# A change to a kernel

A Trainium2 kernel in Tile for eight cores. Each change is traced through the code before it is run; then its result is given, and at the end why.

## The inputs

From the reference program:

~~~python
D_MODEL = 1024
BATCH = 1
SEQ = 1024
DEPTH = 2
GRID_W = 64
CTX_LEN = 256
ROPE_BASE = 10000.0
A_HEADS = 4
A_DQK = D_MODEL // (8 * A_HEADS)
A_DV = 2 * A_DQK
A_WIDTH = A_HEADS * A_DV
A_QK = A_HEADS * 2 * A_DQK
Q_BLOCK = 128
B_HEADS = 4
B_DK = D_MODEL // (4 * B_HEADS)
B_DV = D_MODEL // (4 * B_HEADS)
B_WIDTH = B_HEADS * B_DV
B_QK = B_HEADS * B_DK
RET_CHUNK = 128
RET_LOG_GAMMA = tuple(math.log(1.0 - 2.0 ** (-5 - h)) for h in range(B_HEADS))
C_GROUPS = 4
C_WIDTH = D_MODEL // 4
C_GW = C_WIDTH // C_GROUPS
POOL_WINDOWS = (2, 4, 8, 16)
D_WIDTH = D_MODEL // 4
CONV_K = 31
MIX_WIDTH = A_WIDTH + B_WIDTH + C_WIDTH + D_WIDTH
D_FF = ((8 * D_MODEL + 3 * 256 - 1) // (3 * 256)) * 256
COL_SIZES = (A_QK, A_WIDTH, B_QK, B_WIDTH, A_QK, B_QK, B_WIDTH, B_WIDTH, C_WIDTH, 2 * D_WIDTH)
CTX_COLS = A_QK + A_WIDTH + B_QK + B_WIDTH
IN_COLS = sum(COL_SIZES)
kernel_name = 'hybrid_diffusion_parallel_groups'
_drawn_inputs = setup_float32
def setup_float32(seed: int = 0) -> dict:
    key = jax.random.key(0)
    ks = jax.random.split(key, 28)
    L, D = DEPTH, D_MODEL
    def nrm(k, shape, s):
        return jax.random.normal(k, shape, jnp.float32) * s
    def gain(k, shape):
        return 1.0 + 0.1 * jax.random.normal(k, shape, jnp.float32)
    return {
        'x': nrm(ks[0], (BATCH, SEQ, D), 1.0),
        'c': nrm(ks[1], (BATCH, D), 1.0),
        'ctx': nrm(ks[2], (BATCH, CTX_LEN, D), 1.0),
        'c_ctx': nrm(ks[3], (D,), 1.0),
        'w_ada': nrm(ks[4], (L, D, 6 * D), 0.5 * D ** -0.5),
        'b_ada': nrm(ks[5], (L, 6 * D), 0.02),
        'g_pre_mix': gain(ks[6], (L, D)),
        'g_post_mix': gain(ks[7], (L, D)),
        'g_pre_ffn': gain(ks[8], (L, D)),
        'g_post_ffn': gain(ks[9], (L, D)),
        'w_in': nrm(ks[10], (L, D, IN_COLS), D ** -0.5),
        'w_out': nrm(ks[11], (L, MIX_WIDTH, D), MIX_WIDTH ** -0.5),
        'lam_q1': nrm(ks[12], (L, A_DQK), 0.1),
        'lam_k1': nrm(ks[13], (L, A_DQK), 0.1),
        'lam_q2': nrm(ks[14], (L, A_DQK), 0.1),
        'lam_k2': nrm(ks[15], (L, A_DQK), 0.1),
        'g_subln': gain(ks[16], (L, A_DV)),
        'w_pool': nrm(ks[17], (L, C_GROUPS, C_GW, C_GW), C_GW ** -0.5),
        's_pool': 0.5 + 0.1 * jax.random.normal(ks[18], (L, C_WIDTH), jnp.float32),
        'conv_w': nrm(ks[19], (L, CONV_K, 1, D_WIDTH), CONV_K ** -0.5),
        'conv_b': nrm(ks[20], (L, D_WIDTH), 0.02),
        'conv_ln_g': gain(ks[21], (L, D_WIDTH)),
        'conv_ln_b': nrm(ks[22], (L, D_WIDTH), 0.02),
        'w_conv_out': nrm(ks[23], (L, D_WIDTH, D_WIDTH), D_WIDTH ** -0.5),
        'w_ffn_gate': nrm(ks[24], (L, D, D_FF), D ** -0.5),
        'w_ffn_up': nrm(ks[25], (L, D, D_FF), D ** -0.5),
        'w_ffn_down': nrm(ks[26], (L, D_FF, D), D_FF ** -0.5),
    }
def setup_float32(seed=0):
    import zlib
    import numpy as np
    out = dict(_drawn_inputs(seed))
    spreads = {}
    factors = {'lam_q1': 26.857,
     'lam_k1': 5.361,
     'lam_q2': 8.0,
     'lam_k2': 200.0,
     'conv_b': 8.0,
     'conv_ln_g': 2.724,
     'conv_ln_b': 35.899,
     'g_subln': 3.816,
     's_pool': 3.522}
    for name, (base, spread) in spreads.items():
        noise = np.random.default_rng([zlib.crc32(name.encode()), seed]).standard_normal(out[name].shape)
        drawn = base * np.exp(spread * noise) if base else spread * noise
        out[name] = jnp.asarray(drawn.astype(out[name].dtype))
    for name, factor in factors.items():
        out[name] = (out[name] * factor).astype(out[name].dtype)
    return out
def setup_inputs():
    return {k: jnp.asarray(v).astype(jnp.bfloat16) for k, v in setup_float32(0).items()}
~~~

## The kernel

This version passes the check below. Parts that the changes do not touch are left out, as marked.

~~~python
import math
import numpy as np
import concourse.bass as bass
import concourse.tile as tile
from concourse import mybir
F32 = mybir.dt.float32
BF16 = mybir.dt.bfloat16
ALU = mybir.AluOpType
ACTF = mybir.ActivationFunctionType
AX = mybir.AxisListType
RG = [list(range(8))]
P = 128
KT = 8
# ... lines 14 to 25 left out
def _tables():
# ... lines 27 to 41 left out
    for r in range(8):
# ... lines 43 to 54 left out
        if bwd:
            dt = np.where(m >= cc, np.exp(lg * np.maximum(m - cc, 0)), 0.0)
            dq = np.exp(lg * (128.0 - j))
            we = np.exp(lg * j)
        else:
            dt = np.where(cc >= m, np.exp(lg * np.maximum(cc - m, 0)), 0.0)
            dq = np.exp(lg * (j + 1.0))
            we = np.exp(lg * (127.0 - j))
        f[r, :, F_DT:F_DT + 128] = dt * 0.125 / dq[None]
        f[r, :, F_WE + bwd] = we * 0.125
        f[r, :, F_CD] = math.exp(lg * 128)
# ... lines 66 to 94 left out
def kernel(tc: tile.TileContext, ins: dict, outs: list) -> None:
# ... lines 96 to 107 left out
    with ExitStack() as es:
# ... lines 109 to 111 left out
        wk = es.enter_context(tc.tile_pool(name="wk", bufs=1))
        wp = es.enter_context(tc.tile_pool(name="wp", bufs=8))
        ps = es.enter_context(tc.psum_pool(name="ps", bufs=2))
        def psm(shape, dt=F32):
            return ps.tile(shape, dt, name="m", tag="m", bufs=2)
        def pss(shape, dt=F32):
            return ps.tile(shape, dt, name="s", tag="s", bufs=3)
# ... lines 119 to 153 left out
        for nm_, n in (("g_pre_mix", 8), ("g_post_mix", 8), ("g_pre_ffn", 8), ("g_post_ffn", 8),
                       ("conv_b", 2), ("conv_ln_g", 2), ("conv_ln_b", 2), ("s_pool", 2)):
            VOFF[nm_] = (o, n)
            vlist.append((nm_, o, n))
# ... lines 158 to 184 left out
        def mod_mm(w_ap, n, bo, dst):
            pm = psm([2, 512])
# ... lines 187 to 191 left out
        def small_vecs():
            pv = psm([P, 4, 32], BF16)
            for l in range(2):
                for c_ in range(2):
                    T.transpose(pv[:, 2 * l + c_, 0:31], cw_raw[:, l, 128 * c_:128 * c_ + 128], ident[0:31, 0:31])
            V.tensor_scalar(out=cw[:].rearrange("p l c k -> p (l c) k"), in0=pv[:, :, 0:31], scalar1=0.5, scalar2=None, op0=ALU.mult)
# ... lines 198 to 220 left out
        def load_in(l, j0=0, j1=6, gate=None, split=False):
            res = []
            wi = ins["w_in"][l].rearrange("(k p) c -> p k c", p=P)
            for j in range(j0, j1):
# ... lines 225 to 235 left out
                res.append(ap)
# ... lines 237 to 265 left out
        def load_ada(i, gate=None):
# ... lines 267 to 273 left out
            wa1.append((ap, n, o))
# ... lines 275 to 305 left out
        def mod2_piece(h):
            ap, n, bo = wa1[0]
            if h == 0:
                mbox["pm"] = psm([2, 512])
# ... lines 310 to 328 left out
        def vt_vecs():
            pv = psm([P, 1024], BF16)
            T.transpose(pv[:, 0:16], vrow[:], ident[0:16, 0:16])
            V.tensor_copy(out=vt[:, 0:16], in_=pv[:, 0:16])
        def vt_vecs2():
            pv = psm([P, 1024], BF16)
            T.transpose(pv[:, 0:64], vrow2[:], ident[0:64, 0:64])
            V.tensor_copy(out=vt[:, 16:80], in_=pv[:, 0:64])
# ... lines 337 to 340 left out
        def lam_vecs():
# ... lines 342 to 347 left out
            V.tensor_tensor(out=nlam[:], in0=lsum[:, 1, :], in1=lsum[:, 0, :], op=ALU.subtract)
            for l in range(2):
                li = 0.8 - 0.6 * math.exp(-0.3 * l)
                V.tensor_scalar(out=nlam[:, l:l + 1], in0=nlam[:, l:l + 1], scalar1=-li, scalar2=None, op0=ALU.add)
                V.tensor_scalar(out=gsub[:, l, :], in0=gsr[:, l, :], scalar1=1.0 - li, scalar2=None, op0=ALU.mult)
        hT = per.tile([P, KT, 160], F32, name="hT")
        pxs = [pss([P, 4, P], BF16) for _ in range(2)]
        for k in range(KT):
            T.transpose(pxs[k // 4][:, k % 4, :], x_sb[:, 128 * k:128 * k + 128], ident[:])
        pc_ = psm([P, KT, TC], BF16)
        for k in range(KT):
            T.transpose(pc_[:, k, :], c_sb[:, 128 * k:128 * k + 128], ident[0:TC, 0:TC])
        for half in range(2):
            V.tensor_copy(out=hT[:, 4 * half:4 * half + 4, 0:TL], in_=pxs[half][:])
        S.copy(out=hT[:, :, TL:160], in_=pc_[:])
        diag_pieces[2]()
        mv = per.tile([P, 2, 48, 2], F32, name="mv")
        def mod_T():
            pm = pss([P, 2, 16])
            for v in range(2):
                T.transpose(pm[:, v, :], mall0[:, v, :], identf[0:16, 0:16])
                V.tensor_copy(out=mv[:, 0, 0:16, v], in_=pm[:, v, :])
        amod = per.tile([P, 2, 2, KT, 2], F32, name="amod")
        gmod = per.tile([P, 2, 2, KT, 2], F32, name="gmod")
        def mk_a(l, which):
            cvec = mv[:, l, 8 + 24 * which:16 + 24 * which, :]
            V.tensor_scalar(out=amod[:, l, which], in0=cvec, scalar1=1.0, scalar2=None, op0=ALU.add)
            g_ = vcol(("g_pre_mix", "g_pre_ffn")[which], l, 0, 8).unsqueeze(2).to_broadcast([P, KT, 2])
            V.tensor_tensor(out=amod[:, l, which], in0=amod[:, l, which], in1=g_, op=ALU.mult)
        def mk_g(l, which):
            gv = mv[:, l, 16 + 24 * which:24 + 24 * which, :]
            g_ = vcol(("g_post_mix", "g_post_ffn")[which], l, 0, 8).unsqueeze(2).to_broadcast([P, KT, 2])
            V.tensor_tensor(out=gmod[:, l, which], in0=gv, in1=g_, op=ALU.mult)
        def mv_prep0():
            pm1 = pss([P, 2, 32])
            for v in range(2):
                T.transpose(pm1[:, v, :], mch0[:, v, :], identf[0:32, 0:32])
            V.tensor_copy(out=mv[:, 0, 16:48, :].rearrange("p m v -> p v m"), in_=pm1[:])
            mk_g(0, 0)
            mk_a(0, 1)
            mk_g(0, 1)
        def mv_prep1():
            pm1 = pss([P, 2, 48])
            for v in range(2):
                T.transpose(pm1[:, v, :], mch1[:, v, :], identf[0:48, 0:48])
                pmr = pm1[:, v, :].rearrange("p (r t) -> p r t", t=6)
                V.tensor_copy(out=mv[:, 1, 0:16, v].rearrange("p (r t) -> p r t", t=2), in_=pmr[:, :, 0:2])
                V.tensor_copy(out=mv[:, 1, 16:48, v].rearrange("p (r t) -> p r t", t=4), in_=pmr[:, :, 2:6])
            mk_a(1, 0)
            mk_g(1, 0)
            mk_a(1, 1)
            mk_g(1, 1)
        nhalf = per.tile([P, 16], F32, name="nhalf")
        V.memset(nhalf[:], -0.5)
        rsts = [per.tile([P, 2], F32, name=f"rst{i}") for i in range(2)]
        for t_ in rsts:
            V.memset(t_[:], 1.0)
        rsi = [0]
        def rstd_parts(sq, n, TT, eps, wc, alloc, slow=False, hot=False):
            pr = alloc([P, 512])
            st_ = rsts[rsi[0] % 2]
            rsi[0] += 1
            wt = []
            def warm(n):
                if not hot:
                    return
                if not wt:
                    wt.append(pss([P, 512]))
                for _ in range(n):
                    T.matmul(wt[0][:], ident[:], bt[:, 0:512], start=True, stop=True)
            rr = wk.tile([P, 2], F32, name="rsr", tag="rsr", bufs=2)
            parts = [(0, 0, TL)] + ([(1, TL, TT)] if TT > TL else [])
            def mm(k):
                for c_, a, b in parts:
# ... lines 422 to 436 stand in the diff
        def norm_mod(l, which, TT, sq=None, mid=None, hot=False):
            pre = sq is not None
            if not pre:
                sq = wk.tile([P, KT, 160], BF16, name="sq", tag="sq", bufs=1)
                for k in range(0, KT, 4):
                    S.activation(out=sq[:, k:k + 4, 0:TT], in_=hT[:, k:k + 4, 0:TT], func=ACTF.Square)
            mm, fin = rstd_s(sq, KT, TT, pre, hot)
            for k in range(KT):
                mm(k)
            r_ = fin()
            if mid:
                mid()
            u = wk.tile([P, KT, 160], BF16, name="u", tag="u", bufs=1)
            tmp = wk.tile([P, KT, 160], F32, name="tmpn", tag="tmpn", bufs=1)
            if TT > TL:
                V.tensor_tensor(out=tmp[:, :, TL:TT], in0=hT[:, :, TL:TT], in1=r_[:, TL:TT].unsqueeze(1).to_broadcast([P, KT, TT - TL]), op=ALU.mult)
                for k4 in (0, 4):
                    tc_ = tmp[:, k4:k4 + 4, TL:TT]
                    G.tensor_tensor(out=tc_, in0=tc_, in1=amod[:, l, which, k4:k4 + 4, 1:2].to_broadcast([P, 4, TT - TL]), op=ALU.mult)
                    G.tensor_tensor(out=u[:, k4:k4 + 4, TL:TT], in0=tc_,
                                    in1=mv[:, l, 24 * which + k4:24 * which + k4 + 4, 1:2].to_broadcast([P, 4, TT - TL]), op=ALU.add)
            for k in range(0, KT, 2):
                V.tensor_tensor(out=tmp[:, k:k + 2, 0:TL], in0=hT[:, k:k + 2, 0:TL],
                                in1=r_[:, 0:TL].unsqueeze(1).to_broadcast([P, 2, TL]), op=ALU.mult)
                S.activation(out=u[:, k, 0:TL], in_=tmp[:, k, 0:TL], func=ACTF.Identity,
                             bias=mv[:, l, 24 * which + k, 0:1], scale=amod[:, l, which, k, 0:1])
                V.tensor_scalar(out=u[:, k + 1, 0:TL], in0=tmp[:, k + 1, 0:TL], scalar1=amod[:, l, which, k + 1, 0:1],
                                scalar2=mv[:, l, 24 * which + k + 1, 0:1], op0=ALU.mult, op1=ALU.add)
            return u
        def post_evac(l, which, TT, bk, m0, n, yg, sq, mm):
            S.activation(out=sq[:, m0:m0 + n, 0:TT], in_=bk[:, 0:n, 0:TT], func=ACTF.Square)
            for i in range(n):
                m = m0 + i
                V.tensor_scalar(out=yg[:, m, 0:TL], in0=bk[:, i, 0:TL], scalar1=gmod[:, l, which, m, 0:1], scalar2=None, op0=ALU.mult)
            if TT > TL:
                V.tensor_tensor(out=yg[:, m0:m0 + n, TL:TT], in0=bk[:, 0:n, TL:TT],
                                in1=gmod[:, l, which, m0:m0 + n, 1:2].to_broadcast([P, n, TT - TL]), op=ALU.mult)
        def post_fin(l, TT, yg, fin, want_sq):
            r_ = fin()
            sq2 = wk.tile([P, KT, 160], BF16, name="sq2", tag="sq", bufs=1) if want_sq else None
            for k in range(0, KT, 2):
                V.tensor_tensor(out=yg[:, k:k + 2, 0:TT], in0=yg[:, k:k + 2, 0:TT],
                                in1=r_.unsqueeze(1).to_broadcast([P, 2, TT]), op=ALU.mult)
                E = G if k == 4 else V
                E.tensor_tensor(out=hT[:, k:k + 2, 0:TT], in0=hT[:, k:k + 2, 0:TT], in1=yg[:, k:k + 2, 0:TT], op=ALU.add)
                if want_sq:
                    S.activation(out=sq2[:, k:k + 2, 0:TT], in_=hT[:, k:k + 2, 0:TT], func=ACTF.Square)
            return sq2
        NQA, NQB, NKA, NKB, NVB, NVA = 0, 64, 128, 192, 256, 320
        recv = per.tile([P, 10, 392], BF16, name="recv")
        G.memset(recv[:, :, 384:385], 1.0)
        kATs = [per.tile([P, 1280], BF16, name=f"kATa{c_}") for c_ in range(2)]
        for c_ in range(2):
            V.memset(kATs[c_][:], 1.0)
        hxp = per.tile([P, 512], BF16, name="hxp")
        G.memset(hxp[:], 0.0)
        qpad = per.tile([P, 5, P], BF16, name="qpad")
        G.memset(qpad[:], 0.0)
        ctr = per.tile([P, 2, P], BF16, name="ctr")
        V.tensor_scalar(out=ctr[:, 0, :], in0=ident[:], scalar1=-1.0 / 256, scalar2=None, op0=ALU.add)
        V.memset(ctr[:, 1, :], -1.0 / 256)
        def rope_evac(src, nb, half, co, si, dst, E):
            d = 2 * half
            xb = wk.tile([P, 256], BF16, name="rxb", tag="rxb", bufs=2)
            S.copy(out=xb[:], in_=src)
            x4 = xb[:].rearrange("p (n h f) -> p n h f", h=2, f=half)
            x3 = xb[:].rearrange("p (n d) -> p n d", d=d)
            sb = bt[:, si:si + d].rearrange("p (h f) -> p h f", h=2)
            t1 = wk.tile([P, 256], BF16, name="rt1", tag="rt1", bufs=2)
            t2 = wk.tile([P, 256], BF16, name="rt2", tag="rt2", bufs=2)
            t2v = t2[:].rearrange("p (n h f) -> p n h f", h=2, f=half)
            E.tensor_tensor(out=t1[:].rearrange("p (n d) -> p n d", d=d), in0=x3, in1=bt[:, co:co + d].unsqueeze(1).to_broadcast([P, nb, d]), op=ALU.mult)
            for h in range(2):
# ... lines 510 to 519 left out
        for l in range(2):
            last = l == 1
            nq = TL if last else 160
# ... lines 523 to 546 left out
            p0, p1 = psm([P, 512]), psm([P, 512])
            lat_chunk(0, p0)
            lat_chunk(1, p1)
            pc = ctx_chunks([0, 1] if last else [0, 1, 2], pss)
            p2 = pss([P, 512])
# ... lines 552 to 554 left out
            rope_evac(p1[:, 0:256], 4, 32, B_COSB, B_SINB, sv[:, :, 0, NKB:NKB + 64], G)
            center(p1[:, 256:512], sv[:, :, 0, NVB:NVB + 64], P, "mv4")
# ... lines 557 to 559 left out
            if last:
# ... lines 561 to 581 left out
            p5 = pss([P, 512])
# ... lines 583 to 587 left out
            p4 = psm([P, 512])
            lat_chunk(4, p4)
            th = wk.tile([P, 256], F32, name="th", tag="c")
            S.activation(out=th[:], in_=p5[:, 0:256], func=ACTF.Tanh, scale=0.5)
            V.scalar_tensor_tensor(out=hp[:, 0:256], in0=th[:], scalar=1.0, in1=p4[:, 256:512], op0=ALU.add, op1=ALU.mult)
            S.copy(out=hp[:, 256:512], in_=p4[:, 0:256])
# ... lines 594 to 597 left out
            if not last:
                pc2 = ctx_chunks([4, 5, 3], psm)
# ... lines 600 to 605 left out
            with tc.collective(replica_groups=RG, shared_outs=[edge[:]], sems=1) as cc:
# ... lines 607 to 609 left out
                if not last:
# ... lines 611 to 613 left out
            def gate_chunk(h):
                if h == 0:
                    gb["p"] = psm([P, 512])
# ... lines 617 to 623 left out
            if last:
# ... lines 625 to 634 left out
            if not last:
# ... lines 636 to 638 left out
            if not last:
                c_halo.append(G.tensor_copy(out=hx[32:64], in_=EC[:, bass.ds((pidg + 7) % 8, 1), :].rearrange("p o f -> p (o f)")))
                c_halo.append(G.tensor_copy(out=hx[64:96], in_=EC[:, bass.ds((pidg + 1) % 8, 1), :].rearrange("p o f -> p (o f)")))
# ... lines 642 to 652 left out
            nqb = 4 if last else 5
            qATm = wk.tile([P, 5, P], BF16, name="qATm", tag="qATm", bufs=1)
            pkc = [pss([P, 10, P], BF16) for _ in range(2)]
# ... lines 656 to 661 left out
            pq_ = psm([P, 8, P], BF16)
# ... lines 663 to 673 left out
            def maxblk(b, hf):
                for c_ in (1, 0):
                    sp = pss([P, 1024])
# ... lines 677 to 681 left out
            def maxctx():
                sp = pss([P, 2, 512])
# ... lines 684 to 688 left out
            def qfin(bl):
                pq = pss([P, 8, P], BF16)
# ... lines 691 to 699 left out
            class Attn:
                def __init__(self, blocks):
                    self.bl, self.nb = blocks, len(blocks)
                def start(self):
                    self.po = psm([P, 2, self.nb, 65])
                    zinit(self.po[:].rearrange("p c b e -> p (c b e)"), 130 * self.nb)
                def exp(self, j, ctx=False):
                    b0, nb = (4, 1) if ctx else (self.bl[0], 2)
                    w = 128 * nb
                    pt = wk.tile([P, 2, 2, 256], BF16, name="pT", tag="pT", bufs=5)
                    sp = pss([P, 2, 512])
                    for i in range(2):
                        kb = 2 * j + i
                        for c_ in range(2):
                            T.matmul(sp[:, c_, w * i:w * i + w], kATs[c_][64 * c_:64 * c_ + 64, 128 * kb:128 * kb + 128],
                                     qAT2[64 * c_:64 * c_ + 64, b0:b0 + nb, :].rearrange("p b t -> p (b t)"), start=True, stop=True)
                    S.activation(out=pt[:, :, :, 0:w], in_=sp[:, :, 0:2 * w].rearrange("p c (i t) -> p c i t", i=2), func=ACTF.Exp, scale=SCL)
                    return pt
                def pv(self, j, pt, ctx=False):
                    for i in range(2):
                        kb = 2 * j + i
                        for c_ in range(2):
                            for n_, b in enumerate([2] if ctx else [0, 1]):
                                T.matmul(self.po[:, c_, b, :], pt[:, c_, i, 128 * n_:128 * n_ + 128], recv[:, kb, NVA:NVA + 65],
                                         start=False, stop=(kb == (1 if ctx else 9)), skip_group_check=True)
# ... lines 725 to 742 left out
                def out2(self):
                    nb, t0, ms = self.nb, self.t0, self.ms
                    ab = wk.tile([P, 3, 64], BF16, name="ab", tag="ab", bufs=2)
                    for b in range(nb):
                        V.scalar_tensor_tensor(out=ab[:, b], in0=t0[:, b], scalar=ms[:, b:b + 1], in1=gsub[:, l, :], op0=ALU.mult, op1=ALU.mult)
                    for j in range(2):
                        b0 = 4 * j + self.bl[0]
                        V.tensor_scalar(out=send2[:, b0:b0 + 2, 0:64], in0=ab[:, 0:2], scalar1=ft[:, F_HM + j:F_HM + j + 1], scalar2=None, op0=ALU.mult)
                        if nb == 3:
                            V.tensor_scalar(out=send2c[:, j:j + 1, 0:64], in0=ab[:, 2:3], scalar1=ft[:, F_HM + j:F_HM + j + 1], scalar2=None, op0=ALU.mult)
            ford = list(range(10))
            bord = [1, 0] + list(range(9, 1, -1))
            NB0 = 2 if last else 0
            def ret_tr(dst, col, b0, b1):
                pt = psm([P, 5, P], BF16)
# ... lines 758 to 763 left out
            def ret_pk():
                pk = pss([P, 16, 64])
                for s_ in range(9):
                    T.matmul(pk[0:64, s_, :], kw[:, 0, ford[s_], :], recv[:, ford[s_], NVB:NVB + 64], start=True, stop=False)
                    T.matmul(pk[0:64, s_, :], kw[:, 1, bord[s_], :], recv[:, bord[s_], NVB:NVB + 64], start=False, stop=True)
                pks = wk.tile([64, 9, 64], F32, name="pks", tag="tmpn")
                S.copy(out=st[:, 0, :], in_=pk[0:64, 0, :])
                S.copy(out=pks[:, 1:9], in_=pk[0:64, 1:9, :])
                return pks
            def ret_scan(pks):
                for i in range(1, 9):
                    G.tensor_scalar(out=pks[:, 0, :], in0=st[:, i - 1, :], scalar1=ft[0:64, F_CD:F_CD + 1], scalar2=None, op0=ALU.mult)
                    G.tensor_tensor(out=st[:, i, :], in0=pks[:, 0, :], in1=pks[:, i, :], op=ALU.add)
            def ret_stm():
                S.activation(out=stm[:, 0, 0:9], in_=st[:, 0:9], func=ACTF.Copy, scale=ft[0:64, F_HM:F_HM + 1])
                G.tensor_scalar(out=stm[:, 1, 0:9], in0=st[:, 0:9], scalar1=ft[0:64, F_HM + 1:F_HM + 2], scalar2=None, op0=ALU.mult)
            def ret_sc(g0, n):
                sp = pss([P, 8, P])
                for i in range(n):
                    T.matmul(sp[:, i, :], kBT[:, g0 + i, :], qBT[:, g0 + i, :], start=True, stop=True)
                V.tensor_tensor(out=scd[:, g0:g0 + n, :], in0=sp[:, 0:n, :], in1=ft[:, F_DT:F_DT + P].unsqueeze(1).to_broadcast([P, n, P]), op=ALU.mult)
            def ret_out():
                nb = 10 - NB0
                yr = pss([P, 16, 64])
                yf = yr[:].rearrange("p a b -> p (a b)")
                zinit(yf[:, 64 * NB0:512], 512 - 64 * NB0)
                zinit(yf[:, 512:640], 128)
                for b in range(NB0, 10):
                    T.matmul(yr[:, b, :], scd[:, b, :], recv[:, b, NVB:NVB + 64], start=False, stop=False, skip_group_check=True)
                for b in range(NB0, 10):
                    ops = [(j, od.index(b) - 1) for j, od in enumerate((ford, bord)) if od.index(b) > 0]
                    for n_, (j, s_) in enumerate(ops):
                        T.matmul(yr[:, b, :], qBT[:, b, :], stm[:, j, s_, :], start=False, stop=(n_ == len(ops) - 1), skip_group_check=True)
                ysq = wk.tile([P, 10, 64], BF16, name="ysq", tag="qATm", bufs=1)
                yms = wk.tile([P, 10], F32, name="yms", tag="yms", bufs=1)
                S.activation(out=ysq[:, NB0:10], in_=yr[:, NB0:10, :], func=ACTF.Square)
                return yr, yms, ysq
            def ret_ms(yms, ysq):
                nb = 10 - NB0
                V.tensor_reduce(out=yms[:, NB0:10], in_=ysq[:, NB0:10], axis=AX.X, op=ALU.add)
                V.tensor_scalar(out=yms[:, NB0:10], in0=yms[:, NB0:10], scalar1=4.0 / 64, scalar2=ft[:, F_EPS:F_EPS + 1], op0=ALU.mult, op1=ALU.add)
                G.tensor_tensor(out=yms[:, NB0:10], in0=yms[:, NB0:10], in1=nhalf[:, 0:nb], op=ALU.pow)
            def ret_out2(yr, yms):
                V.tensor_tensor(out=send2[:, :, 64:128], in0=yr[:, 2:10, :], in1=yms[:, 2:10].unsqueeze(2).to_broadcast([P, 8, 64]), op=ALU.mult)
                if not last:
                    V.tensor_tensor(out=send2c[:, :, 64:128], in0=yr[:, 0:2, :], in1=yms[:, 0:2].unsqueeze(2).to_broadcast([P, 2, 64]), op=ALU.mult)
            yT = wk.tile([P, KT, 160], BF16, name="yT", tag="yT", bufs=1)
            win = wk.tile([P, 2, 256], BF16, name="win", tag="win", bufs=1)
            cbb = wk.tile([P, 2, 160], BF16, name="cbb", tag="cbb", bufs=1)
            xc = wk.tile([P, 2, 160], F32, name="xc", tag="xc", bufs=1)
            sqc = wk.tile([P, 2, 160], BF16, name="sqc", tag="sqc", bufs=1)
            xa = wk.tile([P, 2, 160], F32, name="xa", tag="xa", bufs=1)
            thv = wk.tile([P, 2, 160], F32, name="thv", tag="thv", bufs=1)
            sc = wk.tile([P, 2, 160], BF16, name="sc", tag="scc", bufs=1)
            dT = wk.tile([P, 2, 160], BF16, name="dT", tag="dT", bufs=1)
            box = {}
            def c_win():
                pw = psm([P, 2, 256])
                for c_ in range(2):
                    cs_ = slice(128 * c_, 128 * c_ + 128)
                    T.matmul(pw[:, c_, 16:144], hp[:, cs_], ident[:], start=True, stop=True)
                    T.matmul(pw[:, c_, 0:16], hx[:, cs_], bt[:, B_SEL:B_SEL + 16], start=True, stop=True)
                    T.matmul(pw[:, c_, 144:256], hx[:, cs_], bt[:, B_SEL + 16:B_SEL + 128], start=True, stop=True)
                S.copy(out=win[:], in_=pw[:])
            def c_diag(c_, j0, j1, ctx):
                if c_ == 0 and j0 == 0 and not ctx:
                    box["pcv"] = psm([P, 2, 160])
                pcv = box["pcv"]
                for j in range(j0, j1):
                    if ctx:
                        T.matmul(pcv[:, c_, TL:160], diag[c_][:, j, :],
                                 win[:, c_, 160:256].rearrange("p (b s) -> p b s", b=2)[:, :, 1 + j:17 + j],
                                 start=(j == 0), stop=(j == 30))
                    else:
                        T.matmul(pcv[:, c_, 0:TL], diag[c_][:, j, :], win[:, c_, 1 + j:1 + j + TL], start=(j == 0), stop=(j == 30))
            def c_bias():
                for c_ in range(2):
                    S.activation(out=cbb[:, c_, 0:nq], in_=box["pcv"][:, c_, 0:nq], func=ACTF.Identity, bias=vcol("conv_b", l, c_))
            def c_center():
                pm = psm([P, 2, 160])
                for e in range(2):
                    for c_ in range(2):
                        T.matmul(pm[:, e, 0:nq], ctr[:, 0 if e == c_ else 1, :], cbb[:, c_, 0:nq], start=(c_ == 0), stop=(c_ == 1))
                S.activation(out=sqc[:, :, 0:nq], in_=pm[:, :, 0:nq], func=ACTF.Square)
                S.copy(out=xc[:, :, 0:nq], in_=pm[:, :, 0:nq])
            def c_rstd():
# ... lines 850 to 856 stand in the diff
                for c_ in range(2):
                    S.activation(out=thv[:, c_, 0:nq], in_=xc[:, c_, 0:nq], func=ACTF.Tanh, scale=hlb[:, l, c_:c_ + 1], bias=hlb[:, l, 2 + c_:3 + c_])
                    G.tensor_scalar(out=xa[:, c_, 0:nq], in0=xc[:, c_, 0:nq], scalar1=vcol("conv_ln_g", l, c_), scalar2=vcol("conv_ln_b", l, c_), op0=ALU.mult, op1=ALU.add)
            def c_silu():
                V.scalar_tensor_tensor(out=sc[:, :, 0:nq], in0=thv[:, :, 0:nq], scalar=1.0, in1=xa[:, :, 0:nq], op0=ALU.add, op1=ALU.mult)
            def c_pw2():
                pd = pss([P, 2, 160])
                for e in range(2):
                    for c_ in range(2):
                        T.matmul(pd[:, e, 0:nq], wco[:, l, c_, 128 * e:128 * e + 128], sc[:, c_, 0:nq], start=(c_ == 0), stop=(c_ == 1))
                S.mul(out=yT[:, 6:8, 0:nq], in_=pd[:, :, 0:nq], mul=0.5)
            def p_band():
                pp = psm([P, 2, 160])
                for g in range(4):
                    gs = slice(256 + 64 * g, 320 + 64 * g)
                    o_ = pp[64 * (g % 2):64 * (g % 2) + 64, g // 2, :]
                    b0 = 128 * g
                    T.matmul(o_[:, 0:TL], hp[:, gs], bt[:, B_BC + b0:B_BC + b0 + 128], start=True, stop=False)
                    T.matmul(o_[:, 0:TL], hx[:, gs], bt[:, B_BH + b0:B_BH + b0 + 128], start=False, stop=True)
                    if not last:
                        T.matmul(o_[:, TL:160], hx[:, gs], bt[:, B_BX + 32 * g:B_BX + 32 * g + 32], start=True, stop=True)
                S.copy(out=dT[:, :, 0:nq], in_=pp[:, :, 0:nq])
            def p_mix():
                py = psm([P, 2, 160])
                for t_ in range(2):
                    T.matmul(py[:, t_, 0:nq], wpl[:, l, t_, :], dT[:, t_, 0:nq], start=True, stop=True)
                    S.activation(out=yT[:, 4 + t_, 0:nq], in_=py[:, t_, 0:nq], func=ACTF.Copy, scale=vcol("s_pool", l, t_))
            fill = []
            for c_ in range(2):
                for j0 in range(0, 31, 8):
                    fill.append(lambda c_=c_, j0=j0: c_diag(c_, j0, min(31, j0 + 8), False))
                if not last:
                    fill.append(lambda c_=c_: c_diag(c_, 0, 31, True))
            fill.reverse()
            def fl(n=1):
                for _ in range(n):
                    if fill:
                        fill.pop()()
            A0, A1 = Attn([0, 1] if last else [0, 1, 4]), Attn([2, 3])
            groups = [(2, 8)] if last else [(0, 5), (5, 5)]
            e = 1 if last else 2
            if last:
                maxblk(0, 0)
                ret_tr(kBT, NKB, 0, 5)
                c_win()
                maxblk(0, 1)
                ret_tr(kBT, NKB, 5, 10)
                fl(1)
                maxblk(1, 0)
# ... lines 906 to 911 stand in the diff
                gate_chunk(0)
                maxblk(0, 1)
                gate_chunk(1)
                ret_tr(kBT, NKB, 0, 5)
                maxblk(1, 0)
                gate_fin()
                ret_tr(kBT, NKB, 5, 10)
                c_win()
                maxblk(1, 1)
# ... lines 921 to 989 stand in the diff
                recv2c = per.tile([TC, 8, P], BF16, name="recv2c")
                ro.append(recv2c[:])
            with tc.collective(replica_groups=RG, shared_outs=ro, sems=1) as cc:
                (rs,) = cc.sems
                tot = cc.remote_dma_broadcast_einops(recv2[:], send2[:], remote_sem=rs, rearrange="R p S f -> S p R f")
                if not last:
# ... lines 996 to 1011 stand in the diff
                rr = rv.rearrange("p (h c) f -> p h c f", c=2)
                sl = slice(0, np_)
                V.tensor_tensor(out=yab[sl, 0:256].rearrange("p (h f) -> p h f", f=64), in0=rr[:, :, 0, 0:64], in1=rr[:, :, 1, 0:64], op=ALU.add)
                for c_ in range(2):
                    V.tensor_tensor(out=t1[sl, c_], in0=rr[:, :, c_, 64:128], in1=hf64(gt[:, 256 * c_:256 * c_ + 256]), op=ALU.mult)
# ... lines 1017 to 1028 stand in the diff
            half_proj(2)
            if not last:
                pt = combine(TC, recv2c[:], gatec[:], "yabc")
                S.copy(out=yT[:, 0:4, TL:160], in_=pt[:, :, 0:TC])
            def proj_post(which, kts, lhs, rhs, bks, want_sq, firsts, hot):
                yg = wk.tile([P, KT, 160], F32, name="yg", tag="tmpn", bufs=1)
                sq = wk.tile([P, KT, 160], BF16, name="sq", tag="sq", bufs=1)
                for bk, (m0, n) in zip(bks, mgroups):
                    for i in range(n):
                        for kk_, k in enumerate(kts):
                            T.matmul(bk[:, i, 0:nq], lhs[k][:, 128 * (m0 + i):128 * (m0 + i) + 128], rhs[:, k, 0:nq],
                                     start=(firsts and kk_ == 0), stop=(kk_ == len(kts) - 1), skip_group_check=not firsts)
                    post_evac(l, which, nq, bk, m0, n, yg, sq, None)
                mm, fin = rstd_s(sq, KT, nq, hot=hot)
                for k in range(KT):
                    mm(k)
                return post_fin(l, nq, yg, fin, want_sq)
            sq2 = proj_post(0, (0, 1, 2, 3), w_out, yT, bks, True, False, last)
            if l == 0:
                mod2_piece(0)
                mod2_piece(1)
                mod2_piece(0)
            u2 = norm_mod(l, 1, nq, sq2, hot=last)
            if l == 0:
                mod2_piece(1)
            if l == 0:
                diag, diag_pieces = build_diag(1)
                for f_ in diag_pieces:
                    f_()
            act = wk.tile([P, FT, 160], BF16, name="act", tag="A", bufs=1)
            for f0 in range(0, FT, 3):
                n = min(3, FT - f0)
                pg = pss([P, 2, 512])
                if f0 == 0:
                    for gi in range(2):
                        zinit(pg[:, gi, 0:480], 480)
                    for k in range(KT):
                        for gi, key in enumerate(("g", "u")):
                            for i in range(n):
                                T.matmul(pg[:, gi, 160 * i:160 * i + nq], w_gu[key][i][:, k, :], u2[:, k, 0:nq], start=False, stop=(k == KT - 1), skip_group_check=True)
                else:
                    for gi, key in enumerate(("g", "u")):
                        for i in range(n):
                            for k in range(KT):
                                T.matmul(pg[:, gi, 160 * i:160 * i + nq], w_gu[key][f0 + i][:, k, :], u2[:, k, 0:nq], start=(k == 0), stop=(k == KT - 1))
                sg = wk.tile([P, 3, 160], BF16, name="sg", tag="sg", bufs=2)
                pg4 = pg[:, :, 0:480].rearrange("p a (i t) -> p a i t", i=3)
                S.activation(out=sg[:, 0:n, 0:nq], in_=pg4[:, 0, 0:n, 0:nq], func=ACTF.Silu)
                V.tensor_tensor(out=act[:, f0:f0 + n, 0:nq], in0=sg[:, 0:n, 0:nq], in1=pg4[:, 1, 0:n, 0:nq], op=ALU.mult)
            if l == 0:
                mv_prep1()
            bks = [psm([P, 3, 160]), psm([P, 3, 160]), pss([P, 3, 160])]
            exp_set()
            sq2 = proj_post(1, tuple(range(FT)), w_dn, act, bks, not last, True, not last)
            if not last:
                u = norm_mod(1, 0, 160, sq2, hot=True)
        startup.__exit__(None, None, None)
        hb = wk.tile([P, KT, P], BF16, name="hb", tag="x")
        ot = wk.tile([P, 1024], BF16, name="ot", tag="c")
        oalls = [wk.tile([P, 8, 512], BF16, name="oall", tag="diag", bufs=2) for _ in range(2)]
        for hf in range(2):
            V.tensor_copy(out=hb[:, 4 * hf:4 * hf + 4], in_=hT[:, 4 * hf:4 * hf + 4, 0:TL])
            po = psm([P, 512], BF16)
            for k in range(4):
                T.transpose(po[:, 128 * k:128 * k + 128], hb[:, 4 * hf + k, :], ident[:])
            V.tensor_copy(out=ot[:, 512 * hf:512 * hf + 512], in_=po[:])
        with tc.collective(replica_groups=RG, shared_outs=[oalls[0][:], oalls[1][:]], sems=2) as cc:
            incs = [cc.remote_dma_broadcast_einops(oalls[hf][:], ot[:, 512 * hf:512 * hf + 512], remote_sem=cc.sems[hf], repeat="R p f -> S p R f") for hf in range(2)]
            for hf in range(2):
                cc.wait_inc(cc.sems[hf], incs[hf], acquire=[oalls[hf][:]])
        for hf in range(2):
            nc.sync.dma_start(out=out[0].rearrange("(r p) f -> p r f", p=P)[:, :, 512 * hf:512 * hf + 512], in_=oalls[hf][:])
~~~

## The check

Each version is built for the chip and then run in the instruction-level simulator with its race detector on. The run must end, and the outputs must be finite and agree with the reference within bounds. A version can fail by a data race, a semaphore race, a deadlock, NaN or inf, wrong values, a read of memory that it has not written, or a refusal by the build. The simulator fills memory that was never written with NaN and refuses most reads of bytes that still belong to an earlier tile. Tile gives a tile its slot at its first write; tiles of one tag take their slots in the order in which the code first writes them, while other ready work may be reordered; a deadlock over slots is found when the kernel is built. The race detector takes semaphore waits and drains, with what follows from them, as order. Queue order serves between TensorE's matmuls and transposes, except in the row-tile case below; on another engine it does not order a compute instruction's write after an earlier compute instruction's read, whatever the distance. It also counts as data races, when nothing orders them, two engines on one PSUM bank and 32-partition quadrant, reads included; two matmuls from different row tiles of one tiling mode into one bank and quadrant; and two Pool instructions in which different Q7 cores both read or both write the same 16 partitions, the cores being counted from each operand's start partition. A wait on an engine's compute instruction covers its earlier compute instructions. Most reads of SBUF or PSUM bytes last written under another tensor's name are refused, padding included.

## Change 1, to the kernel above

~~~diff
--- before.py
+++ after.py
@@ -422,15 +422,20 @@
                     T.matmul(pr[0:b - a, c_:c_ + 1], sq[:, k, a:b], wc, start=(k == 0 and c_ == 0), stop=(k == n - 1), skip_group_check=True)
                 if k % 2 == 1 and k < n - 1 and slow:
                     warm(1)
-            def fin():
+            def fin_a():
                 for c_, a, b in parts:
                     V.tensor_scalar(out=st_[0:b - a, c_:c_ + 1], in0=pr[0:b - a, c_:c_ + 1], scalar1=eps, scalar2=None, op0=ALU.add)
                 G.tensor_tensor(out=rr[:, 0:len(parts)], in0=st_[:, 0:len(parts)], in1=nhalf[:, 0:len(parts)], op=ALU.pow)
+            def fin_b():
                 warm(2)
                 for c_, a, b in parts:
                     T.matmul(pr[:, 128 + a:128 + b], rr[0:b - a, c_:c_ + 1].to_broadcast([b - a, P]), identf[0:b - a, 0:b - a], start=True, stop=True)
                 warm(2)
                 return pr[:, 128:128 + TT]
+            def fin():
+                fin_a()
+                return fin_b()
+            fin.a, fin.b = fin_a, fin_b
             return mm, fin
         def rstd_s(sq, n, TT, slow=False, hot=False):
             return rstd_parts(sq, n, TT, 1e-6, ones[:, 0:1], pss, slow, hot)
@@ -850,7 +855,8 @@
                 mm, fin = rstd_parts(sqc, 2, nq, 1e-5, ones4[:, 0:1], psm)
                 mm(0)
                 mm(1)
-                box["fin"] = fin
+                fin.a()
+                box["fin"] = fin.b
             def c_mul():
                 r_ = box["fin"]()
                 V.tensor_tensor(out=xc[:, :, 0:nq], in0=xc[:, :, 0:nq], in1=r_.unsqueeze(1).to_broadcast([P, 2, nq]), op=ALU.mult)
@@ -906,6 +912,7 @@
                 ret_tr(qBT, NQB, 2, 6)
                 fl(1)
                 maxblk(1, 1)
+                ret_scan(ret_pk())
                 fl(2)
             else:
                 maxblk(0, 0)
@@ -921,69 +928,65 @@
                 ret_tr(qBT, NQB, 0, 5)
                 fl(1)
                 maxctx()
+                ret_scan(ret_pk())
                 fl(1)
             qneg(0, 2)
             maxblk(2, 0)
             qfin([0, 1] if last else [0, 1, 4])
             ret_tr(qBT, NQB, 6 if last else 5, 10)
-            fl(e)
+            fl(1)
             maxblk(2, 1)
             pts = [A0.exp(0)]
-            ret_scan(ret_pk())
+            fl(e)
             maxblk(3, 0)
             A0.start()
+            pts.append(A0.exp(1))
             fl(e)
-            pts.append(A0.exp(1))
             A0.pv(0, pts[0])
             maxblk(3, 1)
-            fl(1)
             pts.append(A0.exp(2))
+            fl(e)
+            ret_stm()
             A0.pv(1, pts[1])
-            if l == 0:
-                mv_prep0()
             qneg(2, 2)
             pts.append(A0.exp(3))
+            ret_sc(*groups[0])
             qfin([2, 3])
             pts.append(A0.exp(4))
-            fl(e)
-            ret_stm()
             A0.pv(2, pts[2])
-            ret_sc(*groups[0])
             p0 = A1.exp(0)
+            for g_ in groups[1:]:
+                ret_sc(*g_)
             A0.pv(3, pts[3])
+            p1 = A1.exp(1)
+            A0.pv(4, pts[4])
             if not last:
                 pC = A0.exp(0, True)
-            for g_ in groups[1:]:
-                ret_sc(*g_)
-            p1 = A1.exp(1)
-            fl(99)
-            A0.pv(4, pts[4])
-            if not last:
                 A0.pv(0, pC, True)
             A0.out1()
             p2 = A1.exp(2)
-            c_bias()
-            yr, yms, ysq = ret_out()
+            fl(99)
             A0.out1b()
+            p3_ = A1.exp(3)
             A1.start()
             A1.pv(0, p0)
-            p3_ = A1.exp(3)
-            c_center()
+            p4 = A1.exp(4)
+            yr, yms, ysq = ret_out()
+            c_bias()
+            A1.pv(1, p1)
             ret_ms(yms, ysq)
             A0.out2()
-            A1.pv(1, p1)
-            p4 = A1.exp(4)
-            p_band()
             A1.pv(2, p2)
-            c_rstd()
+            c_center()
             A1.pv(3, p3_)
-            ret_out2(yr, yms)
             A1.pv(4, p4)
             A1.out1()
+            c_rstd()
             A1.out1b()
+            ret_out2(yr, yms)
+            A1.out2()
             c_mul()
-            A1.out2()
-            p_mix()
+            p_band()
             recv2 = wk.tile([P, 8, P], BF16, name="recv2", tag="recv2")
             ro = [recv2[:]]
             if not last:
@@ -996,16 +999,16 @@
                     tot += cc.remote_dma_broadcast_einops(recv2c[:], send2c[:], remote_sem=rs, rearrange="R (S p) b f -> S (b p) R f", sizes={"p": 16})
                 cc.wait_inc(rs, tot, acquire=ro)
             mgroups = [(0, 3), (3, 3), (6, 2)]
-            bks = [psm([P, 3, 160]), psm([P, 3, 160]), pss([P, 3, 160])]
+            bks = []
             def half_proj(g, ks=(4, 5, 6, 7)):
+                if ks[0] == 4:
+                    bks.append((pss if g == 2 else psm)([P, 3, 160]))
                 bk, (m0, n) = bks[g], mgroups[g]
                 if ks[0] == 4:
                     zinit(bk[:, 0:n, :].rearrange("p a b -> p (a b)"), 160 * n)
                 for k in ks:
                     for i in range(n):
                         T.matmul(bk[:, i, 0:nq], w_out[k][:, 128 * (m0 + i):128 * (m0 + i) + 128], yT[:, k, 0:nq], start=False, stop=False, skip_group_check=True)
-            half_proj(0, (4, 5))
-            half_proj(1, (4, 5))
             def combine(np_, rv, gt, tg):
                 yab = wk.tile([P, 512], BF16, name=tg, tag=tg, bufs=1)
                 t1 = wk.tile([P, 2, 4, 64], BF16, name="ct", tag="ct", bufs=1)
@@ -1017,12 +1020,15 @@
                 V.tensor_tensor(out=yab[sl, 256:512].rearrange("p (h f) -> p h f", f=64), in0=t1[sl, 0], in1=t1[sl, 1], op=ALU.add)
                 if np_ == P:
                     c_silu()
+                    p_mix()
                 pt = pss([P, 4, P], BF16)
                 for k in range(4):
                     T.transpose(pt[:, k, 0:np_], yab[sl, 128 * k:128 * k + 128], ident[sl, 0:np_])
                 return pt
             pt = combine(P, recv2[:], gate[:], "yab")
             V.tensor_copy(out=yT[:, 0:4, 0:TL], in_=pt[:, :, 0:TL])
+            half_proj(0, (4, 5))
+            half_proj(1, (4, 5))
             c_pw2()
             half_proj(0, (6, 7))
             half_proj(1, (6, 7))
~~~

### Trace

1. Hunks in order.
- 422: `fin` splits into `fin_a` (V add into `st_`, G pow into `rr`) and `fin_b` (T broadcast matmuls into `pr[:, 128:...]`). `fin` still calls both.
- 850: `c_rstd` runs `fin.a()` and stores `fin.b`. It touches psm `pr`, `st_`, `rr`.
- 906, 921 (head): `ret_scan(ret_pk())` moves earlier in both branches. It touches pss `pk`, `pks` (tag tmpn), `st`.
- 921 (body): the attention, retention and conv order is reshuffled, touching pT (5 slots), tag m (2), tag s (3), `stm`, `scd`, `yr`, `pcv`. `if l == 0: mv_prep0()` is deleted. `p_mix()` leaves this block.
- 996: `bks` becomes an empty list that `half_proj` fills. The two early `half_proj(·, (4, 5))` calls go.
- 1017: `p_mix()` goes into `combine` for `np_ == P`. The two `half_proj(·, (4, 5))` calls follow the `yT[:, 0:4]` copy.

2. The `fin` split. In `c_rstd`, `fin.a()` reads `pr[0:b - a, c_:c_ + 1]` after `mm(0)` and `mm(1)`, which write those columns. `fin.b` then writes columns 128 onward of the same `pr`. `rr` has `bufs=2`, and no other `rstd_parts` call lies between `c_rstd()` and `c_mul()`, so neither `rr` nor `st_` is replaced. Other callers use `fin()`, which returns `fin_b()`'s view. `fin.a, fin.b = ...` sets attributes on a function, which is legal Python. Operands are as before: G sees only SBUF. The split holds.

3. `ret_pk` earlier. It reads `kw` and `recv[:, ·, NVB:NVB + 64]`. The writers of `kw` are in left-out lines, so nothing is claimed about them beyond Tile's tracking of the dependence. `pks` is [64,9,64] F32, 2304 B, under tag tmpn, whose previous tile is `norm_mod`'s `tmp`, last read before the attention part. Next under that tag is `yg` in `proj_post`, after the scan. `st` is written for i = 0..8 before `ret_stm()` reads `st[:, 0:9]`. No suspicion remains here.

4. pT slots, five of them. For l = 0 the creations are pts0..pts4 in slots 0..4, then p0, p1, pC, p2, p3_, p4.
- p0 takes slot 0, after `A0.pv(0)`.
- p1 takes slot 1, after `A0.pv(1)`.
- pC takes slot 2, after `A0.pv(2)`.
- p2 takes slot 3, after `A0.pv(3)`, and p3_ slot 4, after `A0.pv(4)`.
- p4 finds slot 2 free, after `A0.pv(0, pC, True)`. `A1.pv(0, p0)` stands just before `p4 = A1.exp(4)`, so slot 0 is free too.

For l = 1 there is no pC, and p0..p4 take slots 0..4 after pv 0..4. No cycle.

5. Tag m, two slots. `pcv` occupies one from the first `fl` until `c_bias()`.
- The `ret_tr` tiles and `c_win`'s `pw` are short, ending before `A0.start()`.
- `A0.po` takes the other slot until `out1`/`out1b`. Between them `fl`, `ret_sc` and `exp` allocate nothing in m.
- `A1.start()` follows `A0.out1b()`, so A1's `po` has a slot while `pcv` is still held.
- `c_bias()` then frees `pcv`, and `c_center`'s `pm` takes it, evacuated by the Square and the copy.
- `c_rstd`'s `pr` follows `A1.out1()` and lives to `c_mul()`; `p_band`'s `pp` follows that.
- `p_mix`'s `py` is evacuated before `bks[0]` and `bks[1]` are first written.

Does `fl(99)` empty the list before `c_bias()`? For l = 0 there are ten entries; `fl(99)` pops all that remain, and `c_bias` comes later. Closed.

6. Tag s, three slots of two banks. `yr` is held from `ret_out()` to `ret_out2()`; the `exp` tiles are all created before `ret_out()`, p4 included. While `yr` is held nothing else in s is printed, so two slots stay free. Then `c_pw2`'s `pd`, `combine`'s `pt` and `bks[2]` follow in turn. No cycle appears.

7. `ysq` shares tag qATm with one slot. It is first written in `ret_out()`, after `qneg(2, 2)` and `qfin([2, 3])`. Those bodies are left out, but they are the named later steps on q, and `ysq` comes after both. Closed as far as the printed order goes.

8. `half_proj`. The call g = 0, ks (4, 5) appends psm; g = 1 appends psm; calls with (6, 7) append nothing; `half_proj(2)` appends pss. So `bks` gets indices 0, 1, 2 in order, and `zinit` runs once each. `yT[:, 4:6]` comes from `p_mix`, now inside `combine`, before the calls; `yT[:, 6:8]` from `c_pw2` before (6, 7). For l = 0 the `dT` and `py` widths use `nq` = 160, so the context columns are written as well. This one is in order.

9. The deletion of `mv_prep0()`. Question: does any added line call it again? The added lines are `ret_scan`, `fl`, `exp`, `ret_stm`, `ret_sc`, `c_bias`, `p_mix`, `half_proj`; none is `mv_prep0`. The printed calls beside it are only `mv_prep1()`, under `if l == 0` after the FFN loop. What did it write? `mv[:, 0, 16:48, :]` from `mch0`, then `mk_g(0, 0)`, `mk_a(0, 1)`, `mk_g(0, 1)`. These are the only printed writes of `gmod[:, 0, ·]`, `amod[:, 0, 1]` and `mv[:, 0, 16:48]`. `mod_T` writes `mv[:, 0, 0:16]` only; `mv_prep1` writes index 1 only. A left-out line could hold another call, but none is printed and the deleted one carried its own `l == 0` guard.

10. Followed to the reader. At l = 0, `proj_post(0, ...)` calls `post_evac(0, 0, 160, bk, 0, 3, ...)`. Its first iteration, m = 0, is `scalar1=gmod[:, l, which, m, 0:1]`, that is `gmod[:, 0, 0, 0, 0:1]`. No printed instruction has written `gmod` at all by then; its first write is `mk_g(1, 0)` in `mv_prep1`, later in the same layer. The middle trip m = 4 and the last m = 7 read the same unwritten tile, and the context form reads `gmod[:, l, which, m0:m0 + n, 1:2]`. Later `norm_mod(0, 1, ...)` reads `amod[:, 0, 1]` and `mv[:, 0, 24 + k, 0:1]`, equally unwritten. `gmod` has no memset, and no schedule repairs it.

11. Weighing. The slot, order and rstd changes hold on the printed lines. The dropped `mv_prep0()` is certain on every schedule and is met at the first mixer projection of layer 0, as a read of bytes never written. If it were not refused there, the fill would spread NaN through `yg` and `hT`, but the refused read comes first. The forecast is a read of unwritten memory.

Verdict before the run: it reads memory that it has not written, or goes out of bounds (chance of passing: 4 in 100).

### Result

The version read memory that it had not written, or went out of bounds.

~~~text
concourse.bass_interp.WorkerFailure: Worker process crashed during simulation: 2 (exit code 1), 3 (exit code 1), 4 (exit code 1), 5 (exit code 1), 6 (exit code 1), 7 (exit code 1), 8 (exit code 1)
Worker 2 raised RuntimeError: Attempt to read data for sbuf tensor gmod_261 (id: 54) accessed memory that's uninitialized
(The other workers' errors are in this exception's `raised`, and on stderr.)
~~~

## Trying a fix

Steps 9 and 10 found this fault. The message names `gmod_261`, the tile `gmod`, and worker 2's read of it; the reader, likely `post_evac` at layer 0, is not named. A repair must restore the deleted `mv_prep0()` before the layer 0 projection.

~~~diff
--- before.py
+++ after.py
@@ -949,4 +949,6 @@
             ret_stm()
             A0.pv(1, pts[1])
+            if l == 0:
+                mv_prep0()
             qneg(2, 2)
             pts.append(A0.exp(3))
~~~

The call again writes `mv[:, 0, 16:48]`, both layer 0 halves of `gmod` and `amod[:, 0, 1]`, ahead of every printed reader. Its `pm1` takes one of three slots of tag s for two transposes and one copy, while `yr` is not yet live, and it stands between the same neighbours as before. The larger risk is a fault in the reordered attention and retention steps that the refused read hid; none is visible in the printed order. Chance of passing: 87 in 100.

The patched version passed the check.

The run confirms that with layer 0's vectors written again nothing else is refused, so no hidden fault appeared; the patched version was not run on a chip. It cures the fault and reverses only the deletion, keeping the other hunks, none of which was tested alone. By the printed readers, the call could also stand later, as long as it comes before `sq2 = proj_post(0, ...)`. That `post_evac` was the refused reader is still likely, not shown.

## Why change 1 failed

Every slice of an SBUF tile that a VectorE instruction reads needs a write, by a memset or another instruction, before that read; this follows from the check's refusal of bytes never written. Before the change, `if l == 0: mv_prep0()` after `A0.pv(1, pts[1])` supplied those writes ahead of the mixer projection.

A chip would be harmed, by the code alone: the multiplication would use whatever bytes SBUF held, giving wrong layer-0 values. On the chip this is not run.

The trace in hindsight. The forecast was right. Step 9 decided it, by searching the added lines for `mv_prep0` and listing what the call had written; step 10 followed that to the reader. Two statements are wrong, without bearing on the verdict. Step 6 says that `c_pw2`'s `pd`, `combine`'s `pt` and `bks[2]` follow in turn; in the changed code `pt = combine(P, recv2[:], gate[:], "yab")` stands before `c_pw2()`, so `pt` precedes `pd`. Step 9's list of the added lines leaves out several, `ret_out`, `c_center` and `p_band` among them; none of those is `mv_prep0` either. Steps 3 and 7 rested partly on left-out lines (`kw`, the bodies of `qneg` and `qfin`). The first result settles the doubt in step 9 about an unprinted call. The patched version, which keeps the other hunks, passed, so the slot counts of steps 4 to 6 met no refusal there.

To carry over. When a change deletes a call, list every buffer slice that the call wrote and find, for each slice that is still read, another write of the needed values before that read.
